# A change to a kernel

A Trainium2 kernel in raw Bass. Each change is traced through the code before it is run; then its result is given, and at the end why.

## The inputs

From the reference program:

~~~python
D_MODEL = 1024
BATCH = 1
SEQ = 256
DEPTH = 1
DEC_BATCH = 1
DEC_SEQ = 2048
PAST_LEN = 128
GRID_W = 64
EPS = 1e-6
N_HEADS = 8
N_KV_HEADS = 2
HEAD_DIM = 64
D_ATTN = N_HEADS * HEAD_DIM
D_KV = N_KV_HEADS * HEAD_DIM
Q_BLOCK = 128
ROPE_THETA = 10000.0
SSM_HEADS = 8
SSM_HEAD_DIM = 64
D_SSM = SSM_HEADS * SSM_HEAD_DIM
SSM_STATE = 64
SSM_GROUPS = 2
CONV_K = 5
CHUNK = 128
D_XBC = D_SSM + 2 * SSM_GROUPS * SSM_STATE
D_MIX = D_ATTN + D_SSM
D_IN_PROJ = D_ATTN + 2 * D_KV + D_SSM + D_XBC + 2 * SSM_HEADS
N_EGROUPS = 4
EXPERTS_PER_GROUP = 8
N_EXPERTS = N_EGROUPS * EXPERTS_PER_GROUP
TOP_K = 2
D_EXPERT = 512
MOE_BLOCK = 128
N_MOD = 6
kernel_name = "hymba_axial_gqa_bissd_hmoe_encoder"
~~~

The reference program's inputs, by name, type and shape:

~~~text
x_prompt: float32 [1, 256, 1024]
x_sample: float32 [1, 2048, 1024]
c_prompt: float32 [1, 1024]
c_sample: float32 [1, 1024]
w_ada: float32 [1, 1024, 6144]
b_ada: float32 [1, 6144]
norm1_g: float32 [1, 1024]
w_in: float32 [1, 1024, 2064]
q_norm_g: float32 [1, 64]
k_norm_g: float32 [1, 64]
attn_out_g: float32 [1, 512]
conv_w: float32 [1, 5, 1, 768]
conv_b: float32 [1, 768]
a_log: float32 [1, 2, 8]
dt_bias: float32 [1, 2, 8]
d_skip: float32 [1, 8]
ssm_norm_g: float32 [1, 512]
w_out: float32 [1, 1024, 1024]
norm2_g: float32 [1, 1024]
w_rg: float32 [1, 1024, 4]
b_rg: float32 [1, 4]
w_re: float32 [1, 4, 1024, 8]
b_re: float32 [1, 4, 8]
w1: float32 [1, 32, 1024, 512]
w3: float32 [1, 32, 1024, 512]
w2: float32 [1, 32, 512, 1024]
final_g: float32 [1024]
~~~

## The kernel

This version passes the check below. Parts that the changes do not touch are left out, as marked.

~~~python
import itertools
import math
from contextlib import ExitStack
import numpy as np
import concourse.bass as bass
from concourse import mybir
F32 = mybir.dt.float32
I32 = mybir.dt.int32
F32R = mybir.dt.float32r
ALU = mybir.AluOpType
ACT = mybir.ActivationFunctionType
AX = mybir.AxisListType
P = 128
D = 1024
KC = D // P
S_PROMPT, S_SAMPLE = 256, 2048
T = S_PROMPT + S_SAMPLE
NT = T // P
NT0 = S_PROMPT // P
ST = 256
NST = T // ST
HD = 64
NH, NKV = 8, 2
# ... lines 24 to 26 left out
SSM_H, SSM_G, SSM_N = 8, 2, 64
D_SSM = 512
D_XBC = D_SSM + 2 * SSM_G * SSM_N
XC = D_XBC // P
# ... lines 31 to 42 left out
MOD_FIRST, MOD_LAST, MOD_PART = 2 * D, 5 * D, 512
MOD_SIDE = 3
TABLE_BLOCKS = MAX_BLOCKS + 4
def wait(eng, sem, value):
    if not (isinstance(value, int) and value <= 0):
        eng.wait_ge(sem, value)
def wait_alone(eng, sem, value, passed):
    if isinstance(value, int):
        wait(eng, sem, value)
    else:
        eng.wait_ge(sem, value)
        eng.sem_inc(passed, 1)
class Tally:
    def __init__(self, eng, sem):
        self.eng, self.sem, self.base, self.n = eng, sem, 0, 0
# ... lines 58 to 65 left out
    def at(self, base):
        self.base, self.n = base, 0
def rows_of(vector, n, length, offset=0):
    return bass.AP(tensor=vector.tensor, offset=offset, ap=[[0, n], [1, length]])
# ... lines 70 to 73 left out
def setup_phase(nc, I, S, R):
    ctx = ExitStack()
    with ctx:
        def sb(name, shape, dt=F32):
            return ctx.enter_context(nc.sbuf_tensor(name, shape, dt))
        def sem(name):
            return ctx.enter_context(nc.semaphore(name))
        NV = 16 + 8 + 8 + TAPS * XC + XC + 4 + 4
        HALF, SIDES = MOD_PART // 2, 2
# ... lines 83 to 89 left out
        ps_m = ctx.enter_context(nc.psum_tensor("ps_mod", [P, 2, 512], F32))
# ... lines 91 to 104 left out
        def _(sp):
            at = 0
# ... lines 107 to 149 left out
                    last = nc.tensor.transpose(ps_x[:, j, k, :], xhat[:, j, k * P:(k + 1) * P], S["ident"][:, :])
# ... lines 151 to 167 left out
            nc.tensor.transpose(ps_c[:, 0:NV], rows[:, :], S["ident"][0:NV, 0:NV]).then_inc(cols_ready, 1)
# ... lines 169 to 191 left out
            nc.vector.tensor_copy(S["cols"][:, :], ps_c[:, 0:NV]).then_inc(cols_done, 1)
# ... lines 193 to 223 left out
def input_phase(nc, I, S, R):
    ctx = ExitStack()
    with ctx:
        def sb(name, shape, dt=F32):
            return ctx.enter_context(nc.sbuf_tensor(name, shape, dt))
        def sem(name):
            return ctx.enter_context(nc.semaphore(name))
# ... lines 231 to 247 left out
        ps_o = ctx.enter_context(nc.psum_tensor("ps_proj", [P, 3, 512], F32))
        consts_in, pool_zero = sem("consts_in"), sem("pool_zero")
# ... lines 250 to 255 left out
        var_ready, rms_ready, qr_ready = sem("head_var_ready"), sem("head_rms_ready"), sem("qr_ready")
# ... lines 257 to 263 left out
        def _(sp):
            def load_x(s):
                for j in range(2):
                    wait_alone(sp, xhat_ready, s * 2 - 1 + j, S["passed"])
                    sp.dma_start(x[:, j, :], I["x_sample"][0, bass.ds((s - 1) * ST + j * P, P), :]).then_inc(x_in[j], 16)
# ... lines 269 to 346 left out
        def _(pe):
# ... lines 348 to 352 left out
                    last = nc.tensor.transpose(ps_x[:, k, :], xhat[:, j, k * P:(k + 1) * P], S["ident"][:, :])
                last.then_inc(x_turned, 1)
            def project(p, j, r, parts):
                at = 0
                for c0, n in parts:
                    for k in range(KC):
                        last = nc.tensor.matmul(ps_o[:, r, at:at + n], n1T[:, p, k, j * P:(j + 1) * P], w[:, k, c0:c0 + n],
                                                start=(k == 0), stop=(k == KC - 1))
                    at += n
                last.then_inc(proj[r], 1)
# ... lines 363 to 373 left out
                    last = nc.tensor.transpose(ps_q[0:HD, h, :], qr[:, j, h * HD:(h + 1) * HD], S["ident"][:, :])
# ... lines 375 to 377 left out
                    last = nc.tensor.transpose(ps_k[0:HD, h, :], qr[:, j, (NH + h) * HD:(NH + h + 1) * HD], S["ident"][:, :])
# ... lines 379 to 408 left out
        def _(dve):
# ... lines 410 to 418 left out
            def heads(s, g, j):
# ... lines 420 to 440 left out
            def keep_qk(s, j):
# ... lines 442 to 444 left out
                nc.vector.tensor_tensor(qTs[HD:P, :, :].bitcast(F32R), ps_q[0:HD, :, :], qTs[0:HD, :, :], ALU.subtract).then_inc(q_staged, 1)
                dve.wait_ge(k_turned, s * 2 + j + 1)
                cols = bass.ds(s * ST + j * P, P)
                nc.vector.tensor_scalar(S["kT1"][0:HD, :, cols], ps_k[0:HD, 0:NKV, :], 1.0, None, ALU.mult)
                split.link(nc.vector.tensor_scalar(S["kT2"][0:HD, :, cols], ps_k[0:HD, 0:NKV, :], 1.0, None, ALU.mult))
                nc.vector.tensor_tensor(S["kT2"][HD:P, :, cols], ps_k[0:HD, 0:NKV, :], S["kT2"][0:HD, :, cols].bitcast(F32),
                                        ALU.subtract).then_inc(k_kept, 1)
# ... lines 452 to 464 left out
            dve.wait_ge(consts_in, 48)
# ... lines 466 to 500 left out
def attention_phase(nc, I, S, R, g):
    first = NT0 * g
    NQ = (NT - NT0) if g else NT0
    KT = NQ
    GQ = NH // NKV
    W = GQ * P
    PART = min(512, KT * P)
    H = KT * P // PART
    NM = NH * H
    HALF = KT // 2
# ... lines 511 to 518 left out
    with ctx:
        def sb(name, shape, dt=F32):
            return ctx.enter_context(nc.sbuf_tensor(f"{name}_{g}", shape, dt))
        def sem(name):
            return ctx.enter_context(nc.semaphore(f"{name}_{g}"))
# ... lines 524 to 542 left out
        ps_m = ctx.enter_context(nc.psum_tensor(f"ps_max_{g}", [P, 2, 512], F32))
        ps_s = ctx.enter_context(nc.psum_tensor(f"ps_scores_{g}", [P, 2, 1024], F32))
        ps_o = ctx.enter_context(nc.psum_tensor(f"ps_attn_{g}", [P, NKV, GQ, P], F32))
# ... lines 546 to 548 left out
        acc_ready, oT_ready, den_ready, o_turned, o_taken = (
            sem(n) for n in ("acc_ready", "oT_ready", "den_ready", "o_turned", "o_taken"))
        fold_ready, ones_ready = sem("fold_ready"), sem("ones_ready")
        block = ctx.enter_context(nc.Block())
        def is_last(t):
            return isinstance(t, int) and t == NQ - 1
        def load_scan(sp):
            for name in ("dt_bias", "a_log", "d_skip"):
                sp.dma_start(S[name][:, :], rows_of(I[name], P, S[name].shape[1])).then_inc(S["ssm_smalls"], 16)
# ... lines 558 to 560 left out
            for c in range(XC):
                for a, b, col in ((0, S_PROMPT, CONV_BASE[0]), (S_PROMPT, T, CONV_BASE[1])):
                    dst = S["cT"][:, a:b] if c == XC - 1 else xb[:, c, a:b]
                    sp.dma_start(dst, rows[:, c, col:col + b - a]).then_inc(S["ssm_in"][c], 16)
# ... lines 565 to 575 left out
        def _(sp):
            def load(dst, t, hi, done):
                rows = slice(0, HD) if hi else slice(HD, P)
                sp.dma_start(dst.bitcast(F32), R["qT"][rows, :, bass.ds((t + first) * P, P)]).then_inc(done, 16)
# ... lines 580 to 592 left out
            for j in range(NJ):
                sp.dma_start(bada[side_rows(j), j // MOD_SIDE, :], rows_of(I["b_ada"], 2, MOD_PART, MOD_FIRST + j * MOD_PART)).then_inc(bada_in, 16)
                k0 = 0 if j else KC // 2
                sp.dma_start(wada[:, j * KC + k0 - KC // 2:(j + 1) * KC - KC // 2, :], wv[:, k0:, mod_cols(MOD_FIRST, j)]).then_inc(ada_in[j // MOD_SIDE], 16)
            for t, p in query_tiles(sp, NQ):
                if not is_last(t):
                    wait_alone(sp, scores, t * NS, S["passed"])
                    load_q(t + 1, 1 - p)
                if not (isinstance(t, int) and t >= NQ - 2):
                    wait_alone(sp, m_scores, (t + 1) * NM, S["passed"])
                    load_for_max(t + 2, p)
                if not (isinstance(t, int) and t == 0):
                    wait_alone(sp, o_taken, t * NKV, S["passed"])
                    sp.dma_start(R["mix"][bass.ds((t + first - 1) * P, P), 0:NH * HD],
                                 ob[:, 1 - p, :, :].rearrange("p h d -> p (h d)")).then_inc(stored[1 - p], 16)
            sp.wait_ge(o_taken, NQ * NKV)
            sp.dma_start(R["mix"][(NQ + first - 1) * P:(NQ + first) * P, 0:NH * HD], ob[:, 1, :, :].rearrange("p h d -> p (h d)")).then_inc(stored[1], 16)
# ... lines 610 to 617 left out
        def _(pe):
# ... lines 619 to 631 left out
                    last = nc.tensor.matmul(ps_m[HD:HD + 1, h // 4, (h % 4) * P:(h % 4 + 1) * P], nm[:, p, h:h + 1], S["ident"][:, :],
                                            start=(h % 4 == 0), stop=(h % 4 == 3), skip_group_check=True)
                last.then_inc(row_ready, 1)
            def score(t, p, n):
# ... lines 636 to 640 left out
                heads = slice(kv * GQ, (kv + 1) * GQ)
                for u in range(2):
                    cols = slice((first + k + u) * P, (first + k + u + 1) * P)
# ... lines 644 to 647 left out
            def weigh(t, p, n):
                kv, k = n // HALF, 2 * (n % HALF)
                if n % HALF == 0:
                    wait(pe, o_taken, t * NKV + kv - 1)
# ... lines 652 to 684 left out
            for n in range(NJ // MOD_SIDE):
# ... lines 686 to 689 left out
                for k in range(KC):
                    for j in range(n * MOD_SIDE, (n + 1) * MOD_SIDE):
                        at = j * KC + k - KC // 2
# ... lines 693 to 696 left out
        def _(act):
            def take_row(t, p):
                act.wait_ge(row_ready, t + 1)
                act.activation(ql[HD:HD + 1, p, :, :], ps_m[HD:HD + 1, :, :].rearrange("p b (h n) -> p (b h) n", n=P), ACT.Copy).then_inc(q_ready, 1)
# ... lines 701 to 707 left out
            def follow(t, p, step):
                if (at := late(t, p, step, D_OT)) and last_of_group(at[2]):
                    kv = at[2] // HALF
                    act.wait_ge(pv_done, at[0] * NS + at[2] + 1)
                    wait(act, o_turned, (at[0] - 1) * NKV + kv + 1)
                    act.activation(oT[:, kv, :, :], ps_o[:, kv, :, :], ACT.Copy).then_inc(oT_ready, 1)
# ... lines 714 to 723 left out
        def _(dve):
            def maximum(t, p, n):
                dve.wait_ge(m_scores, t * NM + n + 1)
                nc.vector.tensor_reduce(mx[:, p, n // H, n % H:n % H + 1], ps_m[:, n % 2, 0:PART], AX.X, ALU.max).then_inc(m_taken, 1)
# ... lines 728 to 731 left out
            def add(t, p, n):
                kv, group, at = n // HALF, t * NKV + n // HALF, n % HALF
# ... lines 734 to 748 left out
            def take(t, p, kv):
                dve.wait_ge(o_turned, t * NKV + kv + 1)
                wait(dve, stored[p], (t - p) * 8)
                nc.vector.reciprocal(den[:, kv, :], ps_o[:, kv, :, HD]).then_inc(den_ready, 1)
                dve.wait_ge(den_ready, t * NKV + kv + 1)
                nc.vector.tensor_tensor(ob[:, p, kv * GQ:(kv + 1) * GQ, :], ps_o[:, kv, :, 0:HD],
                                        den[:, kv, :].rearrange("p (h o) -> p h o", o=1).to_broadcast([P, GQ, HD]), ALU.mult).then_inc(o_taken, 1)
# ... lines 756 to 760 left out
            nc.vector.tensor_tensor(fold[:, :], S["ident"][:, 0:HD], S["ident"][:, HD:P], ALU.add).then_inc(fold_ready, 1)
# ... lines 762 to 779 left out
def ssm_phase(nc, I, S, R):
    ctx = ExitStack()
    H, N2, W = SSM_H, 2 * SSM_H, D_SSM
    GW = W // SSM_G
    HG = SSM_H // SSM_G
    ACS, EA, DT, DTDE, CD, NACS = range(6)
    with ctx:
        def sb(name, shape, dt=F32):
            return ctx.enter_context(nc.sbuf_tensor(name, shape, dt))
        def sem(name):
            return ctx.enter_context(nc.semaphore(name))
        xb = S["x_and_B"][:, :].rearrange("p (c t) -> p c t", c=XC - 1)
        cT, stats, stb, y, masks = S["cT"], S["stats"], S["back_states"], S["y"], S["masks"]
        bias, aneg, dskip = S["dt_bias"], S["a_log"], S["d_skip"]
        work = sb("dt_work", [P, 5, NT, N2])
# ... lines 795 to 797 left out
        sacs = sb("diag_sums", [P, N2, P])
        sm = sb("chunk_stats", [P, 2, 6, N2])
# ... lines 800 to 802 left out
        e = sb("decays", [P, 2, 2, H, P])
# ... lines 804 to 815 left out
        xs_ready, sacs_ready, sm_ready, turned, xt_ready, cbd_ready = (sem(n) for n in ("xs_ready", "sacs_ready", "sm_ready", "turned", "xt_ready", "cbd_ready"))
        bc_ready, e_ready, g_ready, xd_ready, barred_ready = (sem(n) for n in ("bc_ready", "e_ready", "g_ready", "xd_ready", "barred_ready"))
# ... lines 818 to 821 left out
        def _(gp):
            gp.memset(carry[:, :, :], 0.0).then_inc(cleared, 1)
            gp.wait_ge(stats_ready, 1)
            gp.wait_ge(silu_done, XC)
            def split_c(c, p):
                wait_alone(gp, turned, c - 1, S["passed"])
                t = bass.ds(c * P, P)
# ... lines 829 to 838 stand in the diff
                wait_alone(gp, sm_ready, c + 1, S["passed"])
                wait_alone(gp, y_ready, c - 1, S["passed"])
                x3 = xt[:, p, 0:W].rearrange("p (h d) -> p h d", h=H)
                for n, (what, d) in enumerate(((DT, 0), (DT, 1), (DTDE, 0), (DTDE, 1), (None, 0))):
                    f = dskip[:, :] if what is None else sm[:, p, what, d * H:(d + 1) * H]
                    last = nc.gpsimd.tensor_tensor(xd[:, p, n, :].rearrange("p (h d) -> p h d", h=H), x3,
                                                   f.rearrange("p (h o) -> p h o", o=1).to_broadcast([P, H, SSM_N]), ALU.mult)
# ... lines 846 to 857 stand in the diff
            act.wait_ge(smalls, 64)
            own.link(act.activation(aneg[:, :], aneg[:, :], ACT.Exp))
            act.wait_ge(prep_d, 1)
            own.link(act.activation(work[:, 1], work[:, 0], ACT.Abs))
            own.link(act.activation(work[:, 1], work[:, 1], ACT.Exp, scale=-1.0))
# ... lines 863 to 870 left out
            act.activation(stats[:, :, EA, :], stats[:, :, ACS, :], ACT.Exp)
            act.activation(stats[:, :, CD, :], work[:, 4], ACT.Exp)
            own.link(act.activation(work[:, 0], work[:, 1], ACT.Exp))
            act.wait_ge(silu_done, XC)
            def copy_chunk(c, p):
                wait_alone(act, turned, c - 1, S["passed"])
                wait_alone(act, yof_ready, c - 1, S["passed"])
                t = bass.ds(c * P, P)
                act.activation(xs[:, p, :, :], xb[:, :, t], ACT.Copy)
                act.activation(cc[:, p, :], cT[:, t], ACT.Copy).then_inc(xs_ready, 1)
            def rows(c, p):
# ... lines 882 to 885 left out
                act.activation(xt[:, p, 0:W], b_x[:, :], ACT.Copy)
                act.activation(xt[:, p, W:], b_c[:, 0:3 * P], ACT.Copy).then_inc(xt_ready, 1)
            def exps(c, p, d):
                act.wait_ge(sm_ready, c + 1)
                act.wait_ge(bc_ready, c * 2 + d + 1)
                wait(act, yd_ready, c - 1)
                for h in range(H):
                    last = act.activation(e[:, p, d, h, :], b_a[:, h * P:(h + 1) * P], ACT.Exp, bias=sm[:, p, NACS, d * H + h:d * H + h + 1])
                last.then_inc(e_ready, 1)
            def keep_back(c):
                wait_alone(act, st_ready, c + 1, S["passed"])
                for g in range(SSM_G):
                    r = slice(g * SSM_N, (g + 1) * SSM_N)
                    last = act.activation(stb[r, bass.ds(c * -1 + (NT - 1), 1), :], b_s[r, 1, g * GW:(g + 1) * GW].rearrange("p (o n) -> p o n", o=1), ACT.Copy)
# ... lines 900 to 905 left out
            for c, p in query_tiles(act, NT):
                if not (isinstance(c, int) and c == NT - 1):
# ... lines 908 to 910 left out
                    if not (isinstance(c, int) and c == NT - 2):
# ... lines 912 to 916 left out
        def _(pe):
            pe.wait_ge(smalls, 64)
            pe.wait_ge(prep_d, 12)
            nc.tensor.matmul(b_x[:, 0:NT * H], masks[:, 0, :], work[:, 0, :, 0:H], start=True, stop=True).then_inc(sums_ready, 1)
            nc.tensor.matmul(b_c[:, 0:NT * H], masks[:, 1, :], work[:, 0, :, H:N2], start=True, stop=True).then_inc(sums_ready, 1)
            nc.tensor.matmul(b_y[:, 0:NT * N2], masks[:, 2, :], work[:, 0].rearrange("p c h -> p (c h)"), start=True, stop=True).then_inc(sums_ready, 1)
            def turn(c, p):
                pe.wait_ge(xs_ready, c + 1)
                pe.wait_ge(cbd_ready, c + 1)
                wait(pe, xt_ready, c)
                for n in range(4):
                    nc.tensor.transpose(b_x[:, n * P:(n + 1) * P], xs[:, p, n, :], S["ident"][:, :])
# ... lines 929 to 940 stand in the diff
                pe.wait_ge(xd_ready, c + 1)
                wait(pe, carry_ready, c)
                wait(pe, stb_ready, c)
                for d in range(2):
# ... lines 945 to 950 left out
            def inside(c, p, d):
                pe.wait_ge(g_ready, c * 2 + d + 1)
                for h in range(H):
                    last = nc.tensor.matmul(b_y[:, h * SSM_N:(h + 1) * SSM_N], e[:, p, d, h, :], xd[:, p, d, h * SSM_N:(h + 1) * SSM_N],
                                            start=(d == 0 and h == 0), stop=(d == 1 and h == H - 1), skip_group_check=True)
# ... lines 956 to 961 left out
            for c, p in query_tiles(pe, NT):
                more = not (isinstance(c, int) and c == NT - 1)
# ... lines 964 to 973 left out
        def _(dve):
# ... lines 975 to 977 left out
            bc = bias[:, :].rearrange("p (o h) -> p o h", o=1).to_broadcast([P, NT, N2])
# ... lines 979 to 990 left out
            own.link(nc.vector.tensor_tensor(stats[:, :, DT, :], w0, w3, ALU.add))
            nc.vector.tensor_copy(identr[:, :], S["ident"][:, :]).then_inc(barred_ready, 1)
            nc.vector.tensor_scalar(barred[:, :, :], masks[:, 0:2, :], -1.0, 1.0e9, ALU.add, ALU.mult).then_inc(barred_ready, 1)
            nw = aneg[:, :].rearrange("p (o h) -> p o h", o=1).to_broadcast([P, NT, N2])
            own.link(nc.vector.scalar_tensor_tensor(w0, stats[:, :, DT, :], -1.0, nw, ALU.mult, ALU.mult))
            dve.wait_ge(sums_ready, 3)
            nc.vector.tensor_copy(stats[:, :, ACS, 0:H], b_x[:, 0:NT * H].rearrange("p (c h) -> p c h", c=NT))
# ... lines 998 to 1011 left out
            def stage(c, p):
                wait(dve, xd_ready, c - 1)
                wait(dve, e_ready, c * 2 - 2)
                nc.vector.tensor_scalar(sm[:, p], stats[:, bass.ds(c, 1), :, :].rearrange("p o k h -> p (o k) h"), 1.0, None, ALU.mult).then_inc(sm_ready, 1)
# ... lines 1016 to 1021 left out
            def carry_on(c, p):
                dve.wait_ge(st_ready, c + 1)
                wait(dve, yof_ready, c)
                for g in range(SSM_G):
                    r, cols = slice(g * SSM_N, (g + 1) * SSM_N), slice(g * GW, (g + 1) * GW)
# ... lines 1027 to 1030 left out
                for g in range(SSM_G):
                    r, cols = slice(g * SSM_N, (g + 1) * SSM_N), slice(g * GW, (g + 1) * GW)
# ... lines 1033 to 1055 left out
def back_phase(nc, I, S, R):
    ctx = ExitStack()
    H, W = SSM_H, D_SSM
    GW, HG = W // SSM_G, SSM_H // SSM_G
    EA, CD = 1, 4
    SLOTS, PARTS = 4, 3
    with ctx:
        def sb(name, shape, dt=F32):
            return ctx.enter_context(nc.sbuf_tensor(name, shape, dt))
        def sem(name):
            return ctx.enter_context(nc.semaphore(name))
        cT, stats, stb, y = S["cT"], S["stats"], S["back_states"], S["y"]
# ... lines 1068 to 1083 left out
        def _(sp):
# ... lines 1085 to 1088 left out
            sp.dma_start(S["w_out"][:, :, :], I["w_out"].rearrange("l (k p) n -> p (l k) n", p=P)).then_inc(S["w_out_loaded"], 16)
# ... lines 1090 to 1110 left out
        def _(dve):
            for r, g in groups:
                nc.vector.tensor_copy(decay[r, :, :], stats[r, :, CD, H + g * HG:H + (g + 1) * HG]).then_inc(decay_ready, 1)
            dve.wait_ge(decay_ready, SSM_G)
            def decay_into(k):
                wait(dve, carried, k - 1)
                f = decay[:, chunk(k), :].rearrange("p (h o) -> p h o", o=1).to_broadcast([P, HG, SSM_N])
# ... lines 1118 to 1122 left out
            def scale(k):
# ... lines 1124 to 1127 left out
                ea = stats[:, chunk(k), EA, H:2 * H].rearrange("p (g h o) -> p g h o", g=SSM_G, o=1).to_broadcast([P, SSM_G, HG, SSM_N])
# ... lines 1129 to 1156 left out
def output_phase(nc, I, S, R):
    ctx = ExitStack()
    with ctx:
        def sb(name, shape, dt=F32):
            return ctx.enter_context(nc.sbuf_tensor(name, shape, dt))
        def sem(name):
            return ctx.enter_context(nc.semaphore(name))
        NR = NG + NE
        w = S["w_out"]
        wr = sb("router_w", [P, KC, NR])
        br = sb("router_b", [P, NR])
        gate = sb("gate1_rows", [P, 2, D])
# ... lines 1169 to 1190 stand in the diff
        block = ctx.enter_context(nc.Block())
# ... lines 1192 to 1208 stand in the diff
                    sp.dma_start(dst[:, g, :], rows_of(R["mod"], P, D, (g * 6 + k) * D)).then_inc(consts_in, 16)
            with nc.allow_non_contiguous_dma(reason="router weights, a few columns each"):
                sp.dma_start(wr[:, :, 0:NG], I["w_rg"].rearrange("l (k p) n -> p (l k) n", p=P)).then_inc(consts_in, 16)
                for g in range(NG):
                    sp.dma_start(wr[:, :, NG + g * EG:NG + (g + 1) * EG], I["w_re"][0, g].rearrange("(k p) n -> p k n", p=P)).then_inc(consts_in, 16)
            sp.dma_start(br[:, 0:NG], rows_of(I["b_rg"], P, NG)).then_inc(consts_in, 16)
# ... lines 1215 to 1221 stand in the diff
                wait_alone(sp, n2_ready, t + 1, S["passed"])
                sp.dma_start(R["n2"][rows, :], n2[:, p, :]).then_inc(n2_out[p], 16)
            for p in range(2):
                sp.wait_ge(h_out[p], 16 * NT // 2)
                sp.wait_ge(n2_out[p], 16 * NT // 2)
        @block.scalar
        def _(act):
            own = Tally(act, act_own)
            def mix_rms(t, p):
                act.wait_ge(m_in[p], (t - p) * 8 + 16)
                for n, (a, b) in enumerate(SPANS):
                    last = act.activation(junk[:, a:b], m[:, p, a:b], ACT.Square, scale=(b - a) ** -0.5, accum_out=st[:, p, 0, n:n + 1])
                own.link(last)
                act.activation(st[:, p, 1, :], st[:, p, 0, :], ACT.Sqrt, bias=S["eps"][:, :]).then_inc(rms_ready, 1)
            def h_rms(t, p):
                act.wait_ge(h_ready, t + 1)
                own.link(act.activation(junk[:, :], h[:, p, :], ACT.Square, accum_out=hs[:, p, 0:1]))
                act.activation(hs[:, p, 1:2], hs[:, p, 0:1], ACT.Sqrt, scale=1.0 / D, bias=S["eps"][:, :]).then_inc(hs_ready, 1)
# ... lines 1240 to 1250 stand in the diff
            take_n2T(NT - 1, 1)
        @block.tensor
# ... lines 1253 to 1259 stand in the diff
            def turn_n2(t, p):
                pe.wait_ge(n2_ready, t + 1)
                wait(pe, nT_ready, t)
# ... lines 1263 to 1275 stand in the diff
                wait(pe, r_taken, t)
                for k in range(KC):
                    last = nc.tensor.matmul(ps_r[:, 0:NR], n2T[:, p, k, :], wr[:, k, :], start=(k == 0), stop=(k == KC - 1))
                last.then_inc(r_ready, 1)
            pe.wait_ge(consts_in, 16 * 14)
            pe.wait_ge(S["w_out_loaded"], 16)
# ... lines 1282 to 1292 stand in the diff
            route(NT - 2, 0)
            route(NT - 1, 1)
        @block.vector
        def _(dve):
            own = Tally(dve, dve_own)
            def norm_mix(t, p):
# ... lines 1299 to 1310 stand in the diff
                nc.vector.tensor_tensor(h[:, p, :], ps_o[:, :], gate[:, g, :], ALU.mult).then_inc(o_taken, 1)
                dve.wait_ge(o_taken, t + 1)
                dve.wait_ge(x_in[p], (t - p) * 8 + 16)
                nc.vector.tensor_tensor(h[:, p, :], h[:, p, :], x[:, p, :], ALU.add).then_inc(h_ready, 1)
            def norm2(t, p, g):
                dve.wait_ge(hs_ready, t + 1)
                wait(dve, n2_out[p], (t - p) * 8)
                wait(dve, n_turned, t - 1)
                own.link(nc.vector.reciprocal(hs[:, p, 2:3], hs[:, p, 1:2]))
                own.link(nc.vector.scalar_tensor_tensor(n2[:, p, :], h[:, p, :], hs[:, p, 2:3], a2[:, g, :], ALU.mult, ALU.mult))
                nc.vector.tensor_tensor(n2[:, p, :], n2[:, p, :], s2[:, g, :], ALU.add).then_inc(n2_ready, 1)
            def take_logits(t):
# ... lines 1323 to 1341 stand in the diff
            take_logits(NT - 2)
            take_logits(NT - 1)
def load_weights(sp, I, S, e, j, names, done):
    for name in names:
        src = I[name][0, bass.ds(e, 1), :, :].rearrange("o (k p) n -> p (o k) n", p=P)
        n = D if name == "w2" else DE
        dst = S["w2"][:, j, :] if name == "w2" else S["w13"][:, j, ("w1", "w3").index(name), :]
        sp.dma_start(dst.rearrange("p (k n) -> p k n", n=n), src).then_inc(done, 16)
def route_phase(nc, I, S, R):
# ... lines 1351 to 1354 left out
    with ctx:
        def sb(name, shape, dt=F32):
            return ctx.enter_context(nc.sbuf_tensor(name, shape, dt))
        def sem(name):
            return ctx.enter_context(nc.semaphore(name))
# ... lines 1360 to 1391 left out
        def _(sp):
            sp.dma_start(rank_w[:, :], I["const_rank"]).then_inc(loaded, 16)
            sp.dma_start(ones[:, :], I["const_masks"][:, 2, :]).then_inc(loaded, 16)
            sp.dma_start(tables[:, :], rows_of(I["const_tables"], P, 12 + MB)).then_inc(loaded, 16)
            for j in range(NJ):
                cols = mod_cols(MOD_LAST, j)
                sp.dma_start(bada[side_rows(j), :], rows_of(I["b_ada"], 2, MOD_PART, cols.start)).then_inc(ada_in, 16)
                sp.dma_start(wada[:, j], I["w_ada"].rearrange("l (k p) n -> p (l k) n", p=P)[:, :, cols]).then_inc(ada_in, 16)
# ... lines 1400 to 1441 left out
        def _(dve):
# ... lines 1443 to 1456 left out
            V.tensor_tensor(gk[:, 2], lg, over(g1[:, 0, :], NG), ALU.subtract).then_inc(both, 1)
# ... lines 1458 to 1465 left out
            V.tensor_tensor(g1[:, 5, :], g1[:, 2, :], g1[:, 1, :], ALU.subtract).then_inc(both, 1)
# ... lines 1467 to 1544 left out
def expert_phase(nc, I, S, R):
    ctx = ExitStack()
    MB = MAX_BLOCKS
    PIECES, RING, PW = 12, 3, 2048
    UP_END, DOWN_END = (3, 7), (9, 11)
    with ctx:
        def sb(name, shape, dt=F32):
            return ctx.enter_context(nc.sbuf_tensor(name, shape, dt))
        def sem(name):
            return ctx.enter_context(nc.semaphore(name))
# ... lines 1555 to 1562 left out
        wh = sb("weights_rounded", [P, RING, PW], F32R)
        wl = sb("weights_rest", [P, RING, PW], F32R)
# ... lines 1565 to 1593 left out
        def _(sp):
            sp.dma_start(table[:, :, :], R["row_ids"].rearrange("(p b) o -> p b o", p=P)).then_inc(table_in, 16)
            with sp.Fori(1, NE // 2) as i:
                for j in range(2):
                    before = sp.value_load(S["first_block"][0:1, bass.ds(i * 2 + j - 1, 1)], min_val=0, max_val=MB)
                    e = sp.value_load(S["turn_expert"][0:1, bass.ds(i * 2 + j, 1)], min_val=0, max_val=NE - 1)
                    wait_alone(sp, up_split, before + 1, S["passed"])
                    wait_alone(sp, up_in[j], i * 32, S["passed"])
                    load_weights(sp, I, S, e, j, ("w1", "w3"), up_in[j])
                    wait_alone(sp, down_split, before + 1, S["passed"])
                    wait_alone(sp, down_in[j], i * 16, S["passed"])
# ... lines 1605 to 1609 left out
        def _(gp):
            n = pairs(gp)
            def gather(b, j, turn):
                wait_alone(gp, xg_in[j], turn * 16, S["passed"])
                nc.gpsimd.tensor_copy(idx[:, j, :].rearrange("p (a o) -> p a o", a=1), table[:, bass.ds(b, 1), :]).then_inc(idx_ready, 1)
                wait_alone(gp, idx_ready, b + 1, S["passed"])
                wait_alone(gp, turned, b * 2 - 2, S["passed"])
                gp.indirect_dma_start(xg[:, j, :], None, R["n2"], bass.IndirectOffsetOnAxis(ap=idx[:, j, 0:1], axis=0)).then_inc(xg_in[j], 16)
            def scatter(b, j, turn):
                nc.gpsimd.tensor_copy(didx[:, j, :].rearrange("p (a o) -> p a o", a=1), table[:, bass.ds(b, 1), :]).then_inc(didx_ready, 1)
                wait_alone(gp, didx_ready, b + 1, S["passed"])
                wait_alone(gp, y_taken, b * 2 + 4, S["passed"])
# ... lines 1622 to 1636 left out
            for j in range(2):
                wait_alone(gp, xg_in[j], n * 16 + (32 - 16 * j), S["passed"])
# ... lines 1639 to 1646 left out
                    last = nc.tensor.transpose(ps_x[:, k, :], xg[:, j, c0:c0 + P], S["ident"][:, :])
# ... lines 1648 to 1671 left out
                    last = nc.tensor.transpose(ps_h[:, c, :], hb[:, j, c * P:(c + 1) * P], S["ident"][:, :])
# ... lines 1673 to 1707 left out
        def _(act):
# ... lines 1709 to 1711 left out
            def round_weights(i, s, buf):
                if s % PIECES in (0, 4):
                    for j in range(2):
                        wait_alone(act, up_in[j], buf[1 + j] * 32, S["passed"])
                if s % PIECES in (8, 10):
                    for j in range(2):
                        wait_alone(act, down_in[j], buf[1 + j] * 16, S["passed"])
                wait_alone(act, used, i * PIECES + s + 1, S["passed"])
                act.activation(split_piece(wh, s), raw_piece(s, buf[0]), ACT.Copy).then_inc(hi_done, 1)
            def round_x(b, j, r):
                act.wait_ge(turned, b * 2 + r + 1)
                act.activation(xh[:, j, r * 4:r * 4 + 4, :], ps_x[:, :, :], ACT.Copy).then_inc(xh_done, 1)
# ... lines 1724 to 1734 left out
            first = of_block(0)
# ... lines 1736 to 1769 left out
        def _(dve):
# ... lines 1771 to 1791 left out
            first = buffer_of(0)
# ... lines 1793 to 1823 left out
def combine_phase(nc, I, S, R, O):
    ctx = ExitStack()
    RING = 6
    with ctx:
        def sb(name, shape, dt=F32):
            return ctx.enter_context(nc.sbuf_tensor(name, shape, dt))
        def sem(name):
            return ctx.enter_context(nc.semaphore(name))
# ... lines 1832 to 1837 left out
        junk = sb("squares_end", [P, D])
        st = sb("end_stat", [P, 3, 3])
        consts_in = sem("consts_in_c")
        h_in, y_in, stored = ([sem(f"{n}{j}") for j in range(RING)] for n in ("h_in_c", "rows_in", "stored_c"))
        a_ready, summed, gated, res_ready, st_ready, inv_ready, o_ready, act_own = (
# ... lines 1843 to 1849 left out
        def _(sp):
            def load(t):
                wait(sp, gated, t - RING + 1)
                for k in range(2):
                    sp.dma_start(y[:, t % RING, k, :], R["y"][t * P + k * T:(t + 1) * P + k * T, :]).then_inc(y_in[t % RING], 16)
                wait(sp, res_ready, t - RING + 1)
                sp.dma_start(h[:, t % RING, :], R["h"][t * P:(t + 1) * P, :]).then_inc(h_in[t % RING], 16)
# ... lines 1857 to 1862 left out
            for t in range(NT):
# ... lines 1864 to 1866 left out
                dst = O["sample"][0, (t - NT0) * P:(t - NT0 + 1) * P, :] if group(t) else O["prompt"][0, t * P:(t + 1) * P, :]
# ... lines 1868 to 1910 left out
def clear_released(nc):
    numbers = sorted(nc.released_uncleared_semaphores)
    with nc.Block() as block:
        @block.gpsimd
        def _(gp):
            first = previous = numbers[0]
            for n in numbers[1:] + [None]:
                if n != previous + 1:
                    gp.sem_clear(range(first, previous + 1))
                    first = n
                previous = n if n is not None else previous
def program(nc, I, O):
# ... lines 1923 to 1926 left out
    S = {}
    keep = ExitStack()
    with keep:
        def sb(name, shape, dt=F32, stack=keep, side=None):
            S[name] = stack.enter_context(nc.sbuf_tensor(name, shape, dt, side=side))
        S["passed"] = keep.enter_context(nc.semaphore("passed"))
        S["pool_dma"] = {n: keep.enter_context(nc.semaphore(n)) for n in (
            "zero_out", "scattered", "xg_in0", "xg_in1", "y_out0", "y_out1")}
        sb("ident", [P, P])
        sb("eps", [P, 1])
        sb("cols", [P, 16 + 8 + 8 + TAPS * XC + XC + 4 + 4])
# ... lines 1938 to 1963 left out
            sb("x_and_B", [P, (XC - 1) * T], stack=out, side="right")
# ... lines 1965 to 1972 left out
        with out:
            S["w_out"] = S["x_and_B"][:, 0:KC * D].rearrange("p (k n) -> p k n", k=KC)
            S["w_out_loaded"] = out.enter_context(nc.semaphore("w_out_loaded"))
            with scan:
                sb("stats", [P, NT, 6, 2 * SSM_H], stack=scan)
# ... lines 1978 to 2011 left out
def kernel(**inputs):
# ... lines 2013 to 2018 left out
    I = {name: nc.dram_tensor(f"in_{name}", a.shape, mybir.dt.from_np(a.dtype), kind="ExternalInput").ap()
         for name, a in arrays.items()}
    O = {"prompt": nc.dram_tensor("out_prompt", (1, S_PROMPT, D), F32, kind="ExternalOutput").ap(),
         "sample": nc.dram_tensor("out_sample", (1, S_SAMPLE, D), F32, kind="ExternalOutput").ap()}
# ... lines 2023 to 2025 left out
~~~

## The check

Each version is built for the chip and then run in the instruction-level simulator with its race detector on. The run must end, and the outputs must be finite and agree with the reference within bounds. A version can fail by a data race, a semaphore race, a deadlock, NaN or inf, wrong values, a read of memory that it has not written, or a refusal by the build. The simulator fills memory that was never written with NaN and refuses most reads of bytes that still belong to an earlier tile.

## Change 1, to the kernel above

~~~diff
--- before.py
+++ after.py
@@ -829,10 +829,11 @@
                 nc.gpsimd.tensor_tensor(cbd[:, p], cT[:, t].rearrange("p (o n) -> p o n", o=1).to_broadcast([P, SSM_G, P]),
                                         masks[:, 3, 0:SSM_G].rearrange("p (g o) -> p g o", o=1).to_broadcast([P, SSM_G, P]),
                                         ALU.mult).then_inc(cbd_ready, 1)
-            def diag_sums(c, p):
-                wait_alone(gp, bc_ready, c * 2, S["passed"])
-                nc.gpsimd.tensor_tensor(sacs[:, :, :], S["ident"][:, :].rearrange("p (o n) -> p o n", o=1).to_broadcast([P, N2, P]),
-                                        stats[:, bass.ds(c, 1), ACS, :].rearrange("p o h -> p (o h)").rearrange("p (h o) -> p h o", o=1).to_broadcast([P, N2, P]),
+            def diag_sums(c, d):
+                wait_alone(gp, bc_ready, c * 2 + d - 1, S["passed"])
+                heads = slice(d * H, (d + 1) * H)
+                nc.gpsimd.tensor_tensor(sacs[:, heads, :], S["ident"][:, :].rearrange("p (o n) -> p o n", o=1).to_broadcast([P, H, P]),
+                                        stats[:, bass.ds(c, 1), ACS, heads].rearrange("p o h -> p (o h)").rearrange("p (h o) -> p h o", o=1).to_broadcast([P, H, P]),
                                         ALU.mult).then_inc(sacs_ready, 1)
             def scale_x(c, p):
                 wait_alone(gp, xt_ready, c + 1, S["passed"])
@@ -846,12 +847,17 @@
                 last.then_inc(xd_ready, 1)
             split_c(0, 0)
             diag_sums(0, 0)
+            diag_sums(0, 1)
+            split_c(1, 1)
+            diag_sums(1, 0)
             scale_x(0, 0)
             for c, p in query_tiles(gp, NT):
                 if not (isinstance(c, int) and c == NT - 1):
-                    split_c(c + 1, 1 - p)
-                    diag_sums(c + 1, 1 - p)
+                    diag_sums(c + 1, 1)
                     scale_x(c + 1, 1 - p)
+                    if not (isinstance(c, int) and c == NT - 2):
+                        split_c(c + 2, p)
+                        diag_sums(c + 2, 0)
         @block.scalar
         def _(act):
             own = Tally(act, prep_a)
@@ -929,12 +935,13 @@
                 nc.tensor.transpose(b_c[:, 0:P], xs[:, p, 4, :], S["ident"][:, :])
                 nc.tensor.matmul(b_c[:, P:3 * P], xs[:, p, 4, :], cbd[:, p, :, :], start=True, stop=True).then_inc(turned, 1)
             def spread(c, d):
-                pe.wait_ge(sacs_ready, c + 1)
+                pe.wait_ge(sacs_ready, c * 2 + d + 1)
                 wait(pe, e_ready, c * 2 + d)
                 bars = barred[:, d, :].rearrange("p (o n) -> p o n", o=1).to_broadcast([P, 4, P])
                 for n in range(2):
                     nc.tensor.matmul(b_a[:, n * 512:(n + 1) * 512], masks[:, 2, :], sacs[:, d * H + n * 4:d * H + n * 4 + 4, :],
                                      start=True, stop=False)
+                for n in range(2):
                     last = nc.tensor.matmul(b_a[:, n * 512:(n + 1) * 512], identr[:, :], bars, start=False, stop=True)
                 last.then_inc(bc_ready, 1)
             def states(c, p):
@@ -1169,22 +1176,28 @@
         a2 = sb("scale2_rows", [P, 2, D])
         s2 = sb("shift2_rows", [P, 2, D])
         g2 = sb("norm2_row", [P, D])
+        gains = sb("mix_gain_row", [P, D])
         m = sb("mix_rows", [P, 2, D])
         x = sb("residual_rows", [P, 2, D])
-        mT = sb("mix_T", [P, 2, KC, P])
+        mT_first = S["x_and_B"][:, KC * D:KC * D + D].rearrange("p (k n) -> p k n", k=KC)
+        mTh = sb("mix_T_rounded", [P, 2, KC, P], F32R)
+        mTl = sb("mix_T_rest", [P, 2, KC, P], F32R)
+        wh = sb("w_out_rounded", [P, KC, D], F32R)
+        wl = sb("w_out_rest", [P, KC, D], F32R)
         h = sb("h_rows", [P, 2, D])
         n2 = sb("n2_rows", [P, 2, D])
         n2T = sb("n2_T", [P, 2, KC, P])
-        junk = sb("squares_out", [P, D])
+        junk = S["x_and_B"][:, KC * D + D:KC * D + 2 * D]
         st = sb("mix_stat", [P, 2, 3, 3])
         hs = sb("h_stat", [P, 2, 3])
         ps_m = ctx.enter_context(nc.psum_tensor("ps_mixT", [P, KC, P], F32))
         ps_n = ctx.enter_context(nc.psum_tensor("ps_n2T", [P, KC, P], F32))
         ps_o = ctx.enter_context(nc.psum_tensor("ps_out", [P, D], F32))
         ps_r = ctx.enter_context(nc.psum_tensor("ps_router", [P, 512], F32))
-        consts_in = sem("consts_in_o")
+        consts_in, gains_in = sem("consts_in_o"), sem("mix_gain_in")
         m_in, x_in, h_out, n2_out = ([sem(f"{n}{j}") for j in range(2)] for n in ("m_in", "res_in", "h_out", "n2_out"))
-        rms_ready, mn_ready, m_turned, mT_ready, o_ready, o_taken = (sem(n) for n in ("mix_rms_ready", "mn_ready", "m_turned", "mT_ready", "o_ready", "o_taken_o"))
+        rms_ready, mn_ready, m_turned, o_ready, o_taken = (sem(n) for n in ("mix_rms_ready", "mn_ready", "m_turned", "o_ready", "o_taken_o"))
+        mTh_ready, mTl_ready, wh_ready, wl_ready = (sem(n) for n in ("mT_rounded_ready", "mT_rest_ready", "w_out_rounded_ready", "w_out_rest_ready"))
         h_ready, hs_ready, n2_ready, n_turned, nT_ready, r_ready, r_taken = (
             sem(n) for n in ("h_ready", "hs_ready", "n2_ready", "n_turned", "nT_ready", "r_ready", "r_taken"))
         act_own, dve_own = sem("act_own_o"), sem("dve_own_o")
@@ -1192,17 +1205,24 @@
         SPANS = ((0, 512), (512, 768), (768, 1024))
         def is_last(t):
             return isinstance(t, int) and t == NT - 1
+        def before_last(t):
+            return isinstance(t, int) and t >= NT - 2
         def group(t):
             return 0 if isinstance(t, int) and t < NT0 else 1
         @block.sync
         def _(sp):
-            def load(t, p):
-                wait_alone(sp, mn_ready, t - 1, S["passed"])
+            def load_mix(t, p):
+                wait_alone(sp, m_turned, t - 1, S["passed"])
                 sp.dma_start(m[:, p, :], R["mix"][bass.ds(t * P, P), :]).then_inc(m_in[p], 16)
+            def load_x(t, p):
                 wait_alone(sp, h_ready, t - 1, S["passed"])
                 src = I["x_sample"][0, bass.ds((t - NT0) * P, P), :] if group(t) else I["x_prompt"][0, t * P:(t + 1) * P, :]
                 sp.dma_start(x[:, p, :], src).then_inc(x_in[p], 16)
-            load(0, 0)
+            load_mix(0, 0)
+            for name, at in (("attn_out_g", 0), ("ssm_norm_g", 512)):
+                sp.dma_start(gains[:, at:at + 512], rows_of(I[name], P, 512)).then_inc(gains_in, 16)
+            load_mix(1, 1)
+            load_x(0, 0)
             sp.dma_start(g2[:, :], rows_of(I["norm2_g"], P, D)).then_inc(consts_in, 16)
             for g in range(2):
                 for dst, k in ((gate, 2), (s2, 3), (a2, 4)):
@@ -1215,7 +1235,9 @@
             sp.dma_start(br[:, NG:NR], rows_of(I["b_re"], P, NE)).then_inc(consts_in, 16)
             for t, p in query_tiles(sp, NT):
                 if not is_last(t):
-                    load(t + 1, 1 - p)
+                    load_x(t + 1, 1 - p)
+                if not before_last(t):
+                    load_mix(t + 2, p)
                 rows = bass.ds(t * P, P)
                 wait_alone(sp, h_ready, t + 1, S["passed"])
                 sp.dma_start(R["h"][rows, :], h[:, p, :]).then_inc(h_out[p], 16)
@@ -1240,11 +1262,23 @@
             def take_n2T(t, p):
                 act.wait_ge(n_turned, t + 1)
                 act.activation(n2T[:, p], ps_n[:, :, :], ACT.Copy).then_inc(nT_ready, 1)
+            def round_mT(t, p):
+                act.wait_ge(m_turned, t + 1)
+                wait(act, o_ready, t - 1)
+                dst = mT_first[:, :, :] if isinstance(t, int) and t == 0 else mTh[:, p]
+                act.activation(dst, ps_m[:, :, :], ACT.Copy).then_inc(mTh_ready, 1)
             mix_rms(0, 0)
+            mix_rms(1, 1)
+            round_mT(0, 0)
+            act.wait_ge(S["w_out_loaded"], 16)
+            for k in range(KC):
+                act.activation(wh[:, k, :], w[:, k, :], ACT.Copy).then_inc(wh_ready, 1)
             for t, p in query_tiles(act, NT):
-                own.at(1 + t * 2)
+                own.at(2 + t * 2 - (1 if is_last(t) else 0))
                 if not is_last(t):
-                    mix_rms(t + 1, 1 - p)
+                    round_mT(t + 1, 1 - p)
+                if not before_last(t):
+                    mix_rms(t + 2, p)
                 if not (isinstance(t, int) and t == 0):
                     take_n2T(t - 1, 1 - p)
                 h_rms(t, p)
@@ -1253,7 +1287,8 @@
         def _(pe):
             def turn_mix(t, p):
                 pe.wait_ge(mn_ready, t + 1)
-                wait(pe, mT_ready, t)
+                wait(pe, mTh_ready, t)
+                wait(pe, mTl_ready, t - 1)
                 for k in range(KC):
                     last = nc.tensor.transpose(ps_m[:, k, :], m[:, p, k * P:(k + 1) * P], S["ident"][:, :])
                 last.then_inc(m_turned, 1)
@@ -1263,13 +1298,26 @@
                 for k in range(KC):
                     last = nc.tensor.transpose(ps_n[:, k, :], n2[:, p, k * P:(k + 1) * P], S["ident"][:, :])
                 last.then_inc(n_turned, 1)
+            def project_first():
+                pe.wait_ge(mTh_ready, 1)
+                for n in range(2):
+                    for k in range(KC):
+                        last = nc.tensor.matmul(ps_o[:, n * 512:(n + 1) * 512], mT_first[:, k, :], w[:, k, n * 512:(n + 1) * 512],
+                                                start=(k == 0), stop=(k == KC - 1))
+                last.then_inc(o_ready, 1)
             def project(t, p):
-                pe.wait_ge(mT_ready, t + 1)
+                pe.wait_ge(mTh_ready, t + 1)
+                pe.wait_ge(mTl_ready, t)
+                if isinstance(t, int) and t == 1:
+                    pe.wait_ge(wh_ready, KC)
+                    pe.wait_ge(wl_ready, KC)
                 wait(pe, o_taken, t)
                 for n in range(2):
                     for k in range(KC):
-                        last = nc.tensor.matmul(ps_o[:, n * 512:(n + 1) * 512], mT[:, p, k, :], w[:, k, n * 512:(n + 1) * 512],
-                                                start=(k == 0), stop=(k == KC - 1))
+                        cols = slice(n * 512, (n + 1) * 512)
+                        nc.tensor.matmul(ps_o[:, cols], mTh[:, p, k, :], wh[:, k, cols], start=(k == 0), stop=False)
+                        nc.tensor.matmul(ps_o[:, cols], mTh[:, p, k, :], wl[:, k, cols], start=False, stop=False)
+                        last = nc.tensor.matmul(ps_o[:, cols], mTl[:, p, k, :], wh[:, k, cols], start=False, stop=(k == KC - 1))
                 last.then_inc(o_ready, 1)
             def route(t, p):
                 pe.wait_ge(nT_ready, t + 1)
@@ -1282,11 +1330,14 @@
             turn_mix(0, 0)
             for t, p in query_tiles(pe, NT):
                 first = isinstance(t, int) and t == 0
-                project(t, p)
+                if not is_last(t):
+                    turn_mix(t + 1, 1 - p)
+                if first:
+                    project_first()
+                else:
+                    project(t, p)
                 if not first:
                     turn_n2(t - 1, 1 - p)
-                if not is_last(t):
-                    turn_mix(t + 1, 1 - p)
                 if not (isinstance(t, int) and t < 2):
                     route(t - 2, p)
             turn_n2(NT - 1, 1)
@@ -1299,12 +1350,11 @@
                 dve.wait_ge(rms_ready, t + 1)
                 own.link(nc.vector.reciprocal(st[:, p, 2, :], st[:, p, 1, :]))
                 for n, (a, b) in enumerate(SPANS):
-                    last = nc.vector.tensor_scalar(m[:, p, a:b], m[:, p, a:b], st[:, p, 2, n:n + 1], None, ALU.mult)
+                    last = nc.vector.scalar_tensor_tensor(m[:, p, a:b], m[:, p, a:b], st[:, p, 2, n:n + 1], gains[:, a:b], ALU.mult, ALU.mult)
                 last.then_inc(mn_ready, 1)
-            def gain_mix(t, p):
-                dve.wait_ge(m_turned, t + 1)
-                gains = S["cols"][:, 68:76].rearrange("p (k o) -> p k o", o=1).to_broadcast([P, KC, P])
-                nc.vector.tensor_tensor(mT[:, p], ps_m[:, :, :], gains, ALU.mult).then_inc(mT_ready, 1)
+            def rest_mT(t, p):
+                dve.wait_ge(mTh_ready, t + 1)
+                nc.vector.tensor_tensor(mTl[:, p], ps_m[:, :, :], mTh[:, p].bitcast(F32), ALU.subtract).then_inc(mTl_ready, 1)
             def residual(t, p, g):
                 dve.wait_ge(o_ready, t + 1)
                 wait(dve, h_out[p], (t - p) * 8)
@@ -1323,19 +1373,24 @@
                 dve.wait_ge(r_ready, t + 1)
                 nc.vector.tensor_tensor(S["logits"][:, bass.ds(t, 1), :], ps_r[:, 0:NR].rearrange("p (o n) -> p o n", o=1),
                                         br[:, :].rearrange("p (o n) -> p o n", o=1), ALU.add).then_inc(r_taken, 1)
+            dve.wait_ge(gains_in, 32)
+            norm_mix(0, 0)
+            norm_mix(1, 1)
             dve.wait_ge(consts_in, 16 * 14)
             for g in range(2):
                 last = nc.vector.scalar_tensor_tensor(a2[:, g, :], a2[:, g, :], 1.0, g2[:, :], ALU.add, ALU.mult)
             own.link(last)
-            norm_mix(0, 0)
-            gain_mix(0, 0)
             for t, p in query_tiles(dve, NT):
-                own.at(2 + t * 3)
+                own.at(3 + t * 3 - (1 if is_last(t) else 0))
                 if not is_last(t):
-                    norm_mix(t + 1, 1 - p)
+                    rest_mT(t + 1, 1 - p)
+                if not before_last(t):
+                    norm_mix(t + 2, p)
+                if isinstance(t, int) and t == 0:
+                    for k in range(KC):
+                        dve.wait_ge(wh_ready, k + 1)
+                        nc.vector.tensor_tensor(wl[:, k, :], w[:, k, :], wh[:, k, :].bitcast(F32), ALU.subtract).then_inc(wl_ready, 1)
                 residual(t, p, group(t))
-                if not is_last(t):
-                    gain_mix(t + 1, 1 - p)
                 if not (isinstance(t, int) and t < 2):
                     take_logits(t - 2)
                 norm2(t, p, group(t))
~~~

### Trace

1. The hunks in order.
   - ssm `diag_sums(c, d)`: writes half of `sacs`, waits on `bc_ready`, and increments `sacs_ready` twice per chunk.
   - gpsimd calls: `split_c` and `diag_sums(.,0)` are issued one chunk earlier.
   - `spread`: new `sacs_ready` count, and two loops over the two banks of `b_a`.
   - output buffers: `gains`, `mTh`, `mTl`, `wh`, `wl` are new; `mT_first` and `junk` lie in `x_and_B`; `mT` goes.
   - semaphores: `gains_in`, `mTh_ready`, `mTl_ready`, `wh_ready`, `wl_ready` are new; `mT_ready` goes.
   - sync: loading is split into `load_mix` (two ahead) and `load_x`.
   - scalar: `round_mT`, eight `wh` copies, new tally base.
   - tensor: `turn_mix` comes before the projection; `project_first`; three-term `project`.
   - vector: gain folded into `norm_mix`; `rest_mT`; `wl`; new tally base.

2. `sacs` reuse. `diag_sums(c, d)` waits `bc_ready >= 2c+d-1`. `spread(c-1, d)` makes the increment numbered 2(c-1)+d+1 = 2c+d-1, which is the last reader of that half. For (0,0) and (0,1) the values are -1 and 0 and are skipped; for (1,0) it is 1. The halves are heads 0..7 and 8..15, and `sacs[:, d * H + n * 4:...+4]` reads only its own half. Issue order is (0,0), (0,1), (1,0), then per trip (c+1,1), (c+2,0), so `sacs_ready >= 2c+d+1` names the right producer. The last trip with work, c = NT-2, issues only (NT-1,1), for a total of 36.

3. Does the earlier issue form a cycle? `diag_sums(1,0)` now precedes `scale_x(0,0)` and needs `spread(0,0)`. That needs `sacs_ready >= 1` and no `e_ready`. It must come before `states(0)` on TensorE, since the line after `def states` waits `xd_ready >= c+1`. TensorE's call order is among lines left out, so this is not closed by printed text. `spread` itself waits on nothing that comes from `xd`. In a middle trip c, `diag_sums(c+1,1)` needs `spread(c,1)`, which needs `exps(c,0)`. `diag_sums(c+2,0)` needs `spread(c+1,0)` and so `exps(c,1)`. Neither needs `xd` of chunk c+2. `split_c(c+2,p)` waits `turned >= c+1`, so `turn(c)`, the last reader of `cbd[:, p]`, is done.

4. `spread` in PSUM. The new order is start on columns 0:512, start on 512:1024, then one accumulate on each. Could the second start clear the first? The Trainium skill's PSUM page says the zero region is one 2 KiB bank; 512 fp32 fill one, so the groups are in different banks.

5. `x_and_B` has (XC-1)*T = 5*2304 = 11520 floats. `w_out` takes 0:8192, `mT_first` 8192:9216 and `junk` 9216:10240. All fit, are disjoint, and are written before being read: `round_mT(0,0)` writes `mT_first`, and `junk` is only written. The weight DMA fills only 0:8192.

6. Space. Output tiles in bytes: `wr` 1152 and `br` 144; `gate`, `a2`, `s2`, `m`, `x`, `h`, `n2`, `n2T`, `mTh`, `mTl` 10*8192 = 81920; `g2` and `gains` 8192; `wh` and `wl` 65536; `st` and `hs` 96. The sum is 157040. `x_and_B` adds 46080, giving 203120 against about 212992. `ident`, `cols` and `logits` add about 3.4 KB (18*36*4 = 2592 for the logits). About 6.4 KB is left for persistent tiles declared in omitted lines, so the total cannot be formed. It is tight, with no printed overflow.

7. Mix rows. `load_mix(t)` waits `m_turned >= t-1`, meaning `turn_mix(t-2)` has read slot p. `mix_rms(t)` waits `(t-p)*8+16`: t=0 gives 16, t=2 gives 32, t=17 gives 144, nine loads per slot. The next load follows the turn, which follows the scalar wait, so two loads are never in flight together on one `m_in` semaphore. Loads run 0, 1 and then t+2 up to 17. The slot of `st` that `mix_rms(t+2)` writes is free: ACT has waited `m_turned >= t+2`, which implies `norm_mix(t)` is done.

8. `ps_m`. `turn_mix(t)` waits `mTh_ready >= t` and `mTl_ready >= t-1`. `round_mT(t)` is increment t+1 and `rest_mT(t)` is increment t, because tile 0 has none. Both readers of tile t-1 are therefore done. ScalarE and VectorE read the same banks; could they collide? `dve.wait_ge(mTh_ready, t + 1)` makes the vector read follow the scalar one.

9. `mTh` and `mTl` slots. `round_mT(t)` waits `o_ready >= t-1`, which is `project(t-2)`. `rest_mT(t)` follows through `mTh_ready`. `project(t)` waits `mTh_ready >= t+1` and `mTl_ready >= t`. Tile 1 uses slot 1 and tile 2 slot 0 first, each written before it is read.

10. Weight split. ACT waits `w_out_loaded >= 16` before copying. DVE waits `wh_ready >= k+1`, so the load is covered transitively. `project(1)` waits KC on both; tile 1 is an integer trip, since `group(t)` already needs tiles 0 and 1 as integers. `project` keeps one group per bank: start at k=0, then 24 matmuls, and stop at the last. Both operands of each are F32R, written as F32R by ACT or DVE. The product dropped is rest times rest, which is second order. `project_first` is plain fp32.

11. Progress, trip 0. DVE does `norm_mix` 0 and 1. PE turns 0, ACT rounds 0 and copies `wh`, and PE turns 1 (`mTh_ready >= 1`) and runs `project_first`. ACT rounds 1; SP has loaded row tile 2 on `m_turned >= 1`, so `mix_rms(2,0)` runs. DVE does `rest_mT(1)`, `norm_mix(2)`, `wl` and `residual(0)`; ACT then reaches `h_rms(0)`. In middle trip t, `turn_mix(t+1)` needs `norm_mix(t+1)`, `round_mT(t)` and `rest_mT(t)`, all from trip t-1. SP's load t+2 follows the stores of t-1, which depend on `norm2(t-1)`. `take_n2T(t-1)` needs `turn_n2(t-1)` after `project(t)`, whose inputs are ready. The last trips drop the turn and rounding consistently, so no cycle appears.

12. Tallies. ACT: two links before the loop, two per trip, one in trip NT-2, giving 2+2*16+1 = 35 before the last; the base is 2+34-1 = 35. DVE: three before the loop, three per trip, two in trip NT-2, giving 3+48+2 = 53; the base is 3+51-1 = 53.

13. Gains. Two DMAs give 32 and `dve.wait_ge(gains_in, 32)` precedes `norm_mix`. Columns 0:512 are attention and 512:1024 the scan, matching `SPANS` and the store of attention into `0:NH * HD`. The old gains sat in `cols` 68:76, whose source lines are omitted. The new vector op has one per-partition scalar and two SBUF tensors, all starting at partition 0.

14. Two facts rest on unseen lines: TensorE's prologue order in the scan, and the remaining persistent tiles. The riskiest new access is the rewrite of `mTh[:, p]` two tiles later, closed by `wait(act, o_ready, t - 1)`. Every printed chain closes, so a pass is forecast, with space and a run-time stall as the residual risks.

Verdict before the run: it passes the check (chance of passing: 85 in 100).

### Result

The version passed the check. It also gave the right result on a Trainium2 chip.

## Why change 1 passed

A near version deadlocked:

~~~text
DeadlockException: Deadlock detected!
simulate(): machine quiescent with 7 timeline(s) still parked — deadlock:
  The program has branches, so an instruction said to be still to come may never run.
  Core 0: ACT is stuck at I-7948 (Activation, kernel.py:1261): act_own_o (Sem147) is 36 and must be >= 37. Everything found on this core that adds to it has run; ACT I-7946 (Activation, kernel.py:1260) is the last in program order.
  Core 0: PE is stuck at I-8401 (EventSemaphore, just before kernel.py:1299): n2_ready (Sem152) is 17 and must be >= 18. DVE I-8637 (TensorTensor, kernel.py:1371) would add 1, but comes 3 instructions after I-8632, where DVE is stuck.
[cut]
~~~

From that version to this one:

~~~diff
--- before.py
+++ after.py
@@ -1275,5 +1275,5 @@
                 act.activation(wh[:, k, :], w[:, k, :], ACT.Copy).then_inc(wh_ready, 1)
             for t, p in query_tiles(act, NT):
-                own.at(2 + t * 2)
+                own.at(2 + t * 2 - (1 if is_last(t) else 0))
                 if not is_last(t):
                     round_mT(t + 1, 1 - p)
@@ -1382,5 +1382,5 @@
             own.link(last)
             for t, p in query_tiles(dve, NT):
-                own.at(3 + t * 3)
+                own.at(3 + t * 3 - (1 if is_last(t) else 0))
                 if not is_last(t):
                     rest_mT(t + 1, 1 - p)
~~~

The most fragile place is the wait target of the `Tally` counters. `mix_rms` and `norm_mix` now run two tiles ahead, so trip NT-2 = 16 makes one link fewer, and trip 17 starts one lower than `2 + t * 2` or `3 + t * 3` says. In the earlier kernel only the last trip was short, so no later base depended on it.

On ScalarE the links are 2 before the loop, 2 in each of trips 0 to 15 and 1 in trip 16: 35 in all. The passing line gives 2 + 34 - 1 = 35, so `h_rms` waits for 36 and gets it. The near version set 36 and waited for 37. Its message agrees: `act_own_o` "is 36 and must be >= 37", with everything that adds to it already run.

On VectorE the count is 3 + 48 + 2 = 53, and the passing base is 3 + 51 - 1 = 53. The near version set 54. DVE is reported stuck before the `n2_ready` increment that PE needs. The line for its own wait is cut, but `norm2` first waits `hs_ready` at `t + 1`, which ACT's stuck instruction would raise, so DVE's stop follows from ACT's. The one-too-high VectorE base is read from the code and is not shown by the message.

`- (1 if is_last(t) else 0)` is the whole difference. The rule comes from the code: the base must equal the increments really made. The body of `link` is not printed; the message confirms its count.

The trace in hindsight. The forecast was right. Step 12 decided it: its counts of 35 and 53 recount correctly, and the near version's stall at 36 against 37 is exactly what the ScalarE count excludes. One sentence of step 3 is too wide: that `spread` waits on nothing that comes from `xd` holds for `spread(0, 0)`, but later calls wait `e_ready`, and `exps` waits `sm_ready`, which `stage` raises after `wait(dve, xd_ready, c - 1)`. Only earlier chunks are meant there, so no cycle follows. Step 3 rested on TensorE's left-out call order in the scan, and step 6 on persistent tiles in left-out lines; the result settles both, since the build found space and the run ended. Step 14 named the `mTh` reuse as the riskiest access, though the tally base was the more fragile place; the reuse does close on `wait(act, o_ready, t - 1)`.

To carry over. When a pipelined loop is made to prefetch one tile further ahead, recount the increments of each trip near the end, and compare every computed semaphore base with the true total at the start of the last trip.
